# A change to a kernel

A Trainium2 kernel in Tile. Each change is traced through the code before it is run; then its result is given, and at the end why.

## The inputs

From the reference program:

~~~python
D_MODEL = 1024
BATCH = 1
SEQ = 1024
DEPTH = 1
D_MIX = D_MODEL
D_GM = D_MIX // 4
D_RG = D_MIX // 2
D_FT = D_MIX - D_GM - D_RG
GM_HEADS = 4
GM_HEAD_DIM = D_GM // GM_HEADS
GM_CHUNK = 128
RG_HEADS = 8
RG_HEAD_DIM = D_RG // RG_HEADS
RG_CONV = 4
RG_CONV_LEFT = 2
RG_C = 8.0
FT_GROUPS = 4
FT_GROUP_DIM = D_FT // FT_GROUPS
D_FF = 4 * D_MODEL
D_IN = 2 * D_GM + 2 * D_RG + D_FT
SPLITS = (D_GM, 2 * D_GM, 2 * D_GM + D_RG, 2 * D_GM + 2 * D_RG)
EPS = 1e-6
kernel_name = "hybrid_gmlp_rglru_fnet_encoder"
_drawn_inputs = setup_inputs
def setup_inputs(seed: int = 0) -> dict:
    key = jax.random.key(seed)
    ks = jax.random.split(key, 26)
    f32 = jnp.float32
    def nrm(k, shape, scale):
        return jax.random.normal(k, shape, f32) * scale
    def gain(k, shape):
        return 1.0 + 0.05 * jax.random.normal(k, shape, f32)
    u = jax.random.uniform(ks[17], (DEPTH, 2, RG_HEADS, RG_HEAD_DIM), f32, minval=0.9, maxval=0.999)
    a_base = u ** (1.0 / RG_C)
    rg_lam = jnp.log(a_base) - jnp.log1p(-a_base)
    return {
        "x": nrm(ks[0], (BATCH, SEQ, D_MODEL), 1.0),
        "c": nrm(ks[1], (BATCH, D_MODEL), 1.0),
        "w_ada": nrm(ks[2], (DEPTH, D_MODEL, 6 * D_MODEL), 0.5 * D_MODEL ** -0.5),
        "b_ada": nrm(ks[3], (DEPTH, 6 * D_MODEL), 0.01),
        "g_pre_mix": gain(ks[4], (DEPTH, D_MODEL)),
        "g_post_mix": gain(ks[5], (DEPTH, D_MODEL)),
        "w_in": nrm(ks[6], (DEPTH, D_MODEL, D_IN), D_MODEL ** -0.5),
        "gm_ln_g": gain(ks[7], (DEPTH, D_GM)),
        "gm_ln_b": nrm(ks[8], (DEPTH, D_GM), 0.01),
        "gm_w_s": nrm(ks[9], (DEPTH, GM_HEADS, GM_CHUNK, GM_CHUNK), GM_CHUNK ** -0.5),
        "gm_b_s": gain(ks[10], (DEPTH, GM_HEADS, GM_CHUNK)),
        "rg_conv_w": nrm(ks[11], (DEPTH, RG_CONV, D_RG), RG_CONV ** -0.5),
        "rg_conv_b": nrm(ks[12], (DEPTH, D_RG), 0.01),
        "rg_w_a": nrm(ks[13], (DEPTH, 2, RG_HEADS, RG_HEAD_DIM, RG_HEAD_DIM), RG_HEAD_DIM ** -0.5),
        "rg_b_a": nrm(ks[14], (DEPTH, 2, RG_HEADS, RG_HEAD_DIM), 0.01),
        "rg_w_x": nrm(ks[15], (DEPTH, 2, RG_HEADS, RG_HEAD_DIM, RG_HEAD_DIM), RG_HEAD_DIM ** -0.5),
        "rg_b_x": nrm(ks[16], (DEPTH, 2, RG_HEADS, RG_HEAD_DIM), 0.01),
        "rg_lam": rg_lam,
        "ft_w": nrm(ks[18], (DEPTH, FT_GROUPS, FT_GROUP_DIM, FT_GROUP_DIM), FT_GROUP_DIM ** -0.5),
        "ft_b": nrm(ks[19], (DEPTH, FT_GROUPS, FT_GROUP_DIM), 0.01),
        "g_mix_out": gain(ks[20], (DEPTH, D_MIX)),
        "w_out": nrm(ks[21], (DEPTH, D_MIX, D_MODEL), D_MIX ** -0.5),
        "g_pre_ff": gain(ks[22], (DEPTH, D_MODEL)),
        "g_post_ff": gain(ks[23], (DEPTH, D_MODEL)),
        "w_ff1": nrm(ks[24], (DEPTH, D_MODEL, D_FF), D_MODEL ** -0.5),
        "w_ff2": nrm(ks[25], (DEPTH, D_FF, D_MODEL), D_FF ** -0.5),
    }
def setup_inputs(seed=0):
    import zlib
    import numpy as np
    out = dict(_drawn_inputs(seed))
    spreads = {}
    factors = {'b_ada': 3.545,
     'g_pre_mix': 3.517,
     'g_post_mix': 3.531,
     'gm_ln_g': 33.548,
     'gm_ln_b': 64.0,
     'gm_b_s': 33.654,
     'rg_conv_b': 8.0,
     'rg_b_a': 64.0,
     'rg_b_x': 63.607,
     'ft_b': 39.466,
     'g_mix_out': 3.935,
     'g_pre_ff': 3.621,
     'g_post_ff': 3.984}
    for name, (base, spread) in spreads.items():
        noise = np.random.default_rng([zlib.crc32(name.encode()), seed]).standard_normal(out[name].shape)
        drawn = base * np.exp(spread * noise) if base else spread * noise
        out[name] = __import__('jax').numpy.asarray(drawn.astype(out[name].dtype))
    for name, factor in factors.items():
        out[name] = (out[name] * factor).astype(out[name].dtype)
    return out
~~~

## The kernel

This version passes the check below. Parts that the changes do not touch are left out, as marked.

~~~python
from contextlib import nullcontext
import concourse.bass as bass
import concourse.tile as tile
from concourse import mybir
from concourse._compat import with_exitstack
F32 = mybir.dt.float32
F32R = mybir.dt.float32r
AF = mybir.ActivationFunctionType
ALU = mybir.AluOpType
PSUM = bass.MemoryType.PSUM
MUL, ADD, SUB = ALU.mult, ALU.add, ALU.subtract
D = 1024
S = 1024
DFF = 4096
NK = 8
EPS = 1e-6
HALF = ((0, 512), (512, 1024))
PV = {}
_n = 0
for _name, _w in (("b_ada", 48), ("g_pre_mix", 8), ("g_post_mix", 8), ("g_pre_ff", 8), ("g_post_ff", 8),
                  ("g_mix_out", 8), ("conv_w", 16), ("conv_b", 4), ("b_a", 8), ("b_x", 8), ("lam", 8),
                  ("ft_b", 2), ("ln_g", 2), ("ln_b", 2)):
    PV[_name] = (_n, _w)
    _n += _w
NPV = _n
@with_exitstack
def trunk(ctx, tc, xT, c, pv, ident, w_ada, w_k, w_in, w_v, gates, k1, k2, k3, gmft, w_out, w_ff1, w_ff2, out):
    nc = tc.nc
    const = ctx.enter_context(tc.tile_pool(name="const", bufs=1))
    pool = ctx.enter_context(tc.tile_pool(name="pool", bufs=19))
    psum = ctx.enter_context(tc.tile_pool(name="psum", bufs=8, space=PSUM))
    dram = ctx.enter_context(tc.tile_pool(name="dram", bufs=1, space=bass.MemoryType.DRAM))
    V, A, G, T = nc.vector, nc.scalar, nc.gpsimd, nc.tensor
    def tt(name, dt=F32, n=1024):
        return pool.tile([128, n], dt, tag="t", name=name)
    def th(name, dt=F32, n=512):
        return pool.tile([128, n], dt, tag="h", name=name, bufs=9)
    def pb(name="pb"):
        return psum.tile([128, 512], F32, tag="b", name=name)
    def pa(name="pa"):
        return [pb(name), pb(name)]
    def act2(out, ps, func, **kw):
        for h, (a, b) in enumerate(HALF):
            A.activation(out=out[:, a:b], in_=ps[h], func=func, **kw)
    def ctile(name, n, dt=F32, bufs=1):
        return const.tile([128, n], dt, name=name, tag=name, bufs=bufs)
    pvt = ctile("pvt", NPV)
    idt = ctile("idt", 128)
    ones = ctile("ones", 128)
    eps = ctile("eps", 1)
    mod = ctile("mod", 48)
    ab = ctile("ab", 56)
    sp = ctile("sp", 64)
    HL = const.tile([128, 8, 2, 1024], F32R, name="HL", tag="HL")
    big = const.tile([128, 8, 1024], F32, name="big", tag="big")
    x1d = dram.tile([8, 128, 1024], F32, name="x1d", tag="x1d")
    a1, b1, a2, b2, g1, g2, bp1 = (ab[:, i * 8:i * 8 + 8] for i in range(7))
    def col(name, i, n=1):
        a = PV[name][0] + i
        return pvt[:, a:a + n]
    clock = [0.0]
    tasks = []
    busy = [False]
    class Task:
        def __init__(self, gen, delay):
            self.gen, self.at, self.done = gen, clock[0] + delay, False
            tasks.append(self)
        def step(self):
            busy[0] = True
            try:
                self.at = clock[0] + (next(self.gen) or 0.0)
            except StopIteration:
                self.done = True
                tasks.remove(self)
            busy[0] = False
    def spawn(gen, delay=0.0):
        return Task(gen, delay)
    def pump():
        if busy[0]:
            return
        n = 0
        while n < 64:
            due = [t for t in tasks if t.at <= clock[0]]
            if not due:
                return
            min(due, key=lambda t: t.at).step()
            n += 1
    def join(*ts):
        for t in ts:
            while not t.done:
                t.step()
    pe = [None]
    def behind():
        return tc.issue_after(pe[0]) if pe[0] is not None else nullcontext()
    def mm(o, w, x, start, stop, more=False):
        pe[0] = T.matmul(o, w, x, start=start, stop=stop, skip_group_check=more).ins
        n = 1
        for d in o.shape[1:]:
            n *= d
        clock[0] += n / 2400.0 * (4 if w.dtype == F32 else 1)
    def mm3(outs, wh, wl, xs, start, stop, more=False):
        n = len(outs)
        for i in range(n):
            mm(outs[i], wh, xs[i][0], start, False, more)
        for i in range(n):
            mm(outs[i], wh, xs[i][1], False, False, more)
        for i in range(n):
            mm(outs[i], wl, xs[i][0], False, stop, more)
        pump()
    def load(src, n=1024, name="raw", tag="r"):
        r = pool.tile([128, n], F32, tag=tag, name=name, bufs={"r": 4}.get(tag))
        nc.sync.dma_start(out=r, in_=src)
        return r
    def split(src, n=1024, hi=None, lo=None, eng=None):
        hi = tt("hi", F32R, n) if hi is None else hi
        lo = tt("lo", F32R, n) if lo is None else lo
        A.copy(hi, src)
        (eng or V).tensor_tensor(out=lo, in0=src, in1=hi, op=SUB)
        return hi, lo
    wlist = []
    for m in (0, 1, 4, 5):
        wlist.append((("in", m), w_in[m], G))
    for i in range(2):
        wlist.append((("v", i), w_v[i], G))
    for m in (6, 7):
        wlist.append((("in", m), w_in[m], G))
    KO = (6, 7, 0, 1, 2, 3, 4, 5)
    for k in KO:
        wlist.append((("out", k), w_out[k], G))
    for f in range(4):
        wlist.append((("1", f), w_ff1[f], V))
    for b in (0, 1):
        for f in (2 * b, 2 * b + 1):
            wlist.append((("2", f), w_ff2[f], V))
    for f in (30, 31):
        wlist.append((("2", f), w_ff2[f], V))
    windex = {key: i for i, (key, _, _) in enumerate(wlist)}
    wtile, wpos = {}, [0]
    def prep_to(i):
        while wpos[0] <= min(i, len(wlist) - 1):
            key, src, eng = wlist[wpos[0]]
            wtile[key] = split(load(src, tag="r"), eng=eng)
            wpos[0] += 1
    def want(key, ahead=2):
        prep_to(windex[key] + ahead)
        return wtile[key]
    def hx(k, a, b):
        return HL[:, k, 0, a:b], HL[:, k, 1, a:b]
    def rstd(ss, n, dst, w=512):
        c = w // 128
        with behind():
            for i in range(c):
                mm(dst[:, i:i + 1], ss[:, i * 128:(i + 1) * 128], ones[:, 0:1], True, True)
        sd = ctile("sd", 8, bufs=4)
        dg = ctile("dg", 512)
        A.activation(out=sd[:, 0:c], in_=dst[:, 0:c], func=AF.Sqrt, scale=1.0 / n, bias=eps)
        V.reciprocal(sd[:, 4:4 + c], sd[:, 0:c])
        V.tensor_tensor(out=dg[:, 0:w].rearrange("p (i j) -> p i j", i=c),
                        in0=idt.unsqueeze(1).to_broadcast([128, c, 128]),
                        in1=sd[:, 4:4 + c].unsqueeze(2).to_broadcast([128, c, 128]), op=MUL)
        yield 2.6
        with behind():
            mm(dst[:, 0:w], ones, dg[:, 0:w], True, True)
    def run(gen):
        for _ in gen:
            pass
    nc.sync.dma_start(out=pvt, in_=pv)
    cond = tt("cond")
    nc.sync.dma_start(out=cond, in_=c)
    G.memset(ones, 1.0)
    G.memset(eps, EPS)
    def load_x(hh, m):
        a, b = HALF[hh]
        nc.sync.dma_start(out=big[:, m:m + 2, a:b], in_=xT[m:m + 2, :, a:b].rearrange("m p s -> p m s"))
    for m in range(0, 8, 2):
        load_x(0, m)
        if m == 0:
            nc.sync.dma_start(out=idt, in_=ident)
    sg = tt("sg")
    A.activation(out=sg, in_=cond, func=AF.Tanh, scale=0.5)
    V.tensor_scalar(out=sg, in0=sg, scalar1=1.0, scalar2=0.5, op0=ADD, op1=MUL)
    V.tensor_tensor(out=cond, in0=cond, in1=sg, op=MUL)
    def xsum(hh, m, ss, eng):
        a, b = HALF[hh]
        for k in (m, m + 1):
            if k == 0:
                A.activation(out=ss, in_=big[:, k, a:b], func=AF.Square)
                continue
            sq = th("sq")
            A.activation(out=sq, in_=big[:, k, a:b], func=AF.Square)
            eng.tensor_tensor(out=ss, in0=ss, in1=sq, op=ADD)
    wr, ar, wka, wkb = {}, {}, {}, {}
    def stage_load(k):
        wr[k] = load(w_k[k], 768, "wkr", "r")
        ar[k] = (load(w_ada[8 + k], tag="t"), load(w_ada[k], tag="t"))
    def stage_mod(k):
        r1, r0 = ar.pop(k)
        G.tensor_tensor(out=r0, in0=r0, in1=cond, op=MUL)
        V.scalar_tensor_tensor(out=r1, in0=r1, scalar=1.0, in1=cond, op0=MUL, op1=MUL,
                               accum_out=mod[:, 8 + k:9 + k])
        V.scalar_tensor_tensor(out=a1[:, k:k + 1], in0=mod[:, 8 + k:9 + k], scalar=bp1[:, k:k + 1],
                               in1=col("g_pre_mix", k), op0=ADD, op1=MUL)
        raw = wr.pop(k)
        if k % 2 == 0:
            wka[k // 2] = tt("wka", F32R)
        wa, wb = wka[k // 2], tt("wkb", F32R)
        o = (k % 2) * 512
        split(raw[:, 0:256], 256, wa[:, o:o + 256], wa[:, o + 256:o + 512])
        split(raw[:, 256:768], 512, wb[:, 0:512], wb[:, 512:1024])
        wkb[k] = wb
        A.activation(out=r0, in_=r0, func=AF.Copy, accum_out=mod[:, k:k + 1])
        V.tensor_scalar(out=b1[:, k:k + 1], in0=mod[:, k:k + 1], scalar1=col("b_ada", k), scalar2=None, op0=ADD)
    def stage_h(k, hh, rx):
        a, b = HALF[hh]
        xk = big[:, k, a:b]
        V.scalar_tensor_tensor(out=xk, in0=xk, scalar=a1[:, k:k + 1], in1=rx[hh], op0=MUL, op1=MUL)
        A.activation(out=HL[:, k, 0, a:b], in_=xk, func=AF.Identity, bias=b1[:, k:k + 1])
        V.scalar_tensor_tensor(out=HL[:, k, 1, a:b], in0=xk, scalar=b1[:, k:k + 1], in1=HL[:, k, 0, a:b],
                               op0=ADD, op1=SUB)
    def kw(k, m):
        if m < 2:
            o = (k % 2) * 512 + m * 128
            return wka[k // 2][:, o:o + 128], wka[k // 2][:, o + 256:o + 384]
        o = (m - 2) * 128
        return wkb[k][:, o:o + 128], wkb[k][:, o + 512:o + 640]
    def stage_mm(k, hh, ps, ms):
        for m in ms:
            mm3([ps[m]], *kw(k, m), [hx(k, *HALF[hh])], k == 0, k == 7)
    rx = pa("rx")
    ss0 = th("ss")
    for m in range(0, 8, 2):
        xsum(0, m, ss0, V)
    stage_load(0)
    stage_load(1)
    V.tensor_scalar(out=bp1, in0=col("b_ada", 8, 8), scalar1=1.0, scalar2=None, op0=ADD)
    run(rstd(ss0, D, rx[0]))
    stage_mod(0)
    stage_h(0, 0, rx)
    stage_load(2)
    stage_mod(1)
    ss1 = th("ss")
    ps = [pb("zk%d" % i) for i in range(6)]
    def evac_z(m, ps, hh, eng):
        a, b = HALF[hh]
        src = ps[m]
        if eng is A:
            A.copy(big[:, 2 + m, a:b], src)
        else:
            V.tensor_copy(big[:, 2 + m, a:b], src)
    for k in range(8):
        stage_mm(k, 0, ps, range(6))
# ... lines 252 to 261 left out
        if k == 6:
            run(rstd(ss1, D, rx[1]))
    def consts():
        lam = col("lam", 0, 8)
        V.tensor_scalar(out=s0, in0=lam, scalar1=-1.0, scalar2=None, op0=MUL)
        V.tensor_tensor(out=s1, in0=lam, in1=s0, op=ALU.max)
        A.activation(out=s2, in_=s1, func=AF.Exp, scale=-1.0)
        V.tensor_scalar(out=s1, in0=s2, scalar1=2.0, scalar2=None, op0=ADD)
        V.reciprocal(s1, s1)
        V.tensor_tensor(out=s1, in0=s1, in1=s2, op=MUL)
        V.tensor_tensor(out=s2, in0=s1, in1=s1, op=MUL)
        V.tensor_scalar(out=s3, in0=s2, scalar1=2.0 / 19, scalar2=2.0 / 17, op0=MUL, op1=ADD)
# ... lines 274 to 276 left out
        V.tensor_tensor(out=s3, in0=s3, in1=s1, op=MUL)
        V.tensor_scalar(out=s0, in0=s0, scalar1=0.0, scalar2=None, op0=ALU.max)
        V.tensor_tensor(out=s3, in0=s3, in1=s0, op=ADD)
        V.tensor_scalar(out=m4, in0=s3, scalar1=-4.0, scalar2=None, op0=MUL)
        V.tensor_scalar(out=p2, in0=s3, scalar1=2.0, scalar2=None, op0=MUL)
        V.tensor_scalar(out=bah, in0=col("b_a", 0, 8), scalar1=0.5, scalar2=None, op0=MUL)
        V.tensor_scalar(out=bxh, in0=col("b_x", 0, 8), scalar1=0.5, scalar2=None, op0=MUL)
# ... lines 284 to 301 left out
    def ada(blk):
        r = load(w_ada[blk], tag="r")
        V.scalar_tensor_tensor(out=r, in0=r, scalar=1.0, in1=cond, op0=MUL, op1=MUL,
                               accum_out=mod[:, blk:blk + 1])
    def vec(dst, blk, gname, one):
        V.tensor_tensor(out=dst, in0=mod[:, blk:blk + 8], in1=col("b_ada", blk, 8), op=ADD)
        if one:
            V.tensor_scalar(out=dst, in0=dst, scalar1=1.0, scalar2=None, op0=ADD)
        if gname:
            V.tensor_tensor(out=dst, in0=dst, in1=col(gname, 0, 8), op=MUL)
    def ada_all():
        for blk in range(16, 48):
            ada(blk)
            yield 2.6
        vec(g1, 16, "g_post_mix", False)
        vec(b2, 24, None, False)
        vec(a2, 32, "g_pre_ff", True)
        vec(g2, 40, "g_post_ff", False)
    def z_mm(m, halves=(0, 1), p=None, ahead=2):
        wh, wl = want(("in", m), ahead)
        p = pa("z") if p is None else p
        for k in range(8):
            cs = slice(k * 128, k * 128 + 128)
            mm3([p[h] for h in halves], wh[:, cs], wl[:, cs],
                [hx(k, *HALF[h]) for h in halves], k == 0, k == 7)
        return p
    xr_t, xs_t = {}, {}
    def conv(t):
        z = big[:, 2 + t, :]
        xr = tt("xr")
        V.tensor_scalar(out=xr, in0=z, scalar1=col("conv_w", 8 + t), scalar2=col("conv_b", t), op0=MUL, op1=ADD)
        for k, (o0, o1, i0, i1) in ((0, (2, 1024, 0, 1022)), (1, (1, 1024, 0, 1023)), (3, (0, 1023, 1, 1024))):
            V.scalar_tensor_tensor(out=xr[:, o0:o1], in0=z[:, i0:i1], scalar=col("conv_w", k * 4 + t),
                                   in1=xr[:, o0:o1], op0=MUL, op1=ADD)
            yield 0.9
        xr_t[t] = xr
        xs_t[t] = split(xr)
    gs_t = {}
    def gate_w(t):
        gr = load(gates[t], 512, "graw")
        gs = tt("gs", F32R)
        split(gr, 512, gs[:, 0:512], gs[:, 512:1024])
        gs_t[t] = gs
    def rg(t):
        gs = gs_t.pop(t)
        xh, xl = xs_t.pop(t)
# ... lines 348 to 387 left out
        G.tensor_tensor(out=st[0][1], in0=st[0][1], in1=st[1][1], op=ADD)
# ... lines 389 to 405 left out
    def ysplit(k, hh):
        a, b = HALF[hh]
        split(big[:, k, a:b], 512, HL[:, k, 0, a:b], HL[:, k, 1, a:b])
# ... lines 409 to 425 left out
    def ft_fold(t):
        z = big[:, 6 + t, :]
        P = tt("pq")
        G.tensor_copy(P[:, 0:513:512], z[:, 0:513:512])
        G.tensor_tensor(out=P[:, 1:512], in0=z[:, 1:512], in1=z[:, 1023:512:-1], op=ADD)
        G.tensor_tensor(out=P[:, 513:1024], in0=z[:, 1:512], in1=z[:, 1023:512:-1], op=SUB)
        q = P[:, 512:1024]
        F = tt("fo")
        G.tensor_tensor(out=F[:, 0:256], in0=P[:, 0:256], in1=P[:, 512:256:-1], op=ADD)
        G.tensor_tensor(out=F[:, 256:512], in0=P[:, 0:256], in1=P[:, 512:256:-1], op=SUB)
        G.memset(F[:, 512:513], 0.0)
        G.tensor_tensor(out=F[:, 513:768], in0=q[:, 1:256], in1=q[:, 511:256:-1], op=SUB)
        G.tensor_tensor(out=F[:, 768:1023], in0=q[:, 1:256], in1=q[:, 511:256:-1], op=ADD)
# ... lines 439 to 443 left out
    def ft_g():
        gt = th("ftg")
        p = pb("gp")
        for t in range(2):
            for i in range(2):
                o = (t * 2 + i) * 128
                mm(p[:, o:o + 128], kt[2][:, 514 + i * 128:642 + i * 128], gm[:, 768 + t * 128:896 + t * 128],
                   True, True)
        A.copy(gt, p)
        return gt
    def ft_a(t, F, ex, gt):
        p = pa("fa")
        for j in range(8):
            o = (t * 2 + j // 4) * 128
            mm(p[j // 4][:, (j % 4) * 128:(j % 4) * 128 + 128], F[:, j * 128:j * 128 + 128], gt[:, o:o + 128], True, True)
            pump()
        q = pb("fx")
        mm(q[:, 0:128], ex, gt[:, t * 256:t * 256 + 128], True, True)
        at, ax = tt("at"), th("ax", F32, 128)
        act2(at, p, AF.Copy)
        A.copy(ax, q[:, 0:128])
        return at, ax
# ... lines 466 to 473 left out
        for dst, pairs in ((Es, ((ba[4], sinE[0]), (ba[5], sinE[1]))),
                           (Ec, ((ba[0], cosE[0]), (ba[1], cosE[1]), (ax, cosE[2]))),
                           (Os, ((ba[6], sinO[0]), (ba[7], sinO[1]))),
                           (Oc, ((ba[2], cosO[0]), (ba[3], cosO[1])))):
# ... lines 478 to 486 left out
        V.scalar_tensor_tensor(out=y[:, 0:513:2], in0=Ec, scalar=b, in1=Es, op0=ADD, op1=SUB)
        V.scalar_tensor_tensor(out=y[:, 514:1024:2], in0=Ec[:, 255:0:-1], scalar=b, in1=Es[:, 255:0:-1], op0=ADD, op1=ADD)
        V.scalar_tensor_tensor(out=y[:, 1:512:2], in0=Oc, scalar=b, in1=Os, op0=ADD, op1=SUB)
        V.scalar_tensor_tensor(out=y[:, 513:1024:2], in0=Oc[:, ::-1], scalar=b, in1=Os[:, ::-1], op0=ADD, op1=ADD)
    def rg_all():
        for t in range(4):
            if t + 1 < 4:
                gate_w(t + 1)
                nxt = conv(t + 1)
            else:
                nxt = iter(())
            for w in rg(t):
                yield w
                next(nxt, None)
            for w in nxt:
                yield w
# ... lines 503 to 519 left out
    F = [ft_fold(t) for t in range(2)]
    for t in range(1):
        act2(big[:, t, :], z_mm(t, ahead=1), AF.Copy)
    FA = [ft_a(t, *F[t], gt) for t in range(2)]
# ... lines 524 to 535 left out
        A.activation(out=big[:, t, :], in_=big[:, t, :], func=AF.Gelu_apprx_tanh)
    for t in range(2):
        A.activation(out=graw[t], in_=graw[t], func=AF.Gelu_apprx_tanh)
        V.tensor_tensor(out=big[:, 2 + t, :], in0=big[:, 2 + t, :], in1=graw[t], op=MUL)
# ... lines 540 to 546 left out
    def vchunk(n):
        return vs[n // 4][:, (n % 4) * 256:(n % 4) * 256 + 256]
    def lnorm():
# ... lines 550 to 552 left out
        mv3 = mv.rearrange("p (n k) -> p n k", k=2)
        A.activation(out=rsv[:, 0:8], in_=mv3[:, :, 1], func=AF.Sqrt, bias=eps)
        yield 0.1
        V.reciprocal(rsv[:, 0:8], rsv[:, 0:8])
        V.scalar_tensor_tensor(out=rsv[:, 8:16], in0=mv3[:, :, 0], scalar=-1.0, in1=rsv[:, 0:8], op0=MUL, op1=MUL)
        for n in range(8):
            V.tensor_scalar(out=vchunk(n), in0=vchunk(n), scalar1=rsv[:, n:n + 1], scalar2=rsv[:, 8 + n:9 + n],
                            op0=MUL, op1=ADD)
            yield 0.4
    tln = spawn(lnorm(), 0.0)
    pump()
    tgf = [spawn(norm_group((6, 7), 256), 1.0)]
    def smix():
        tg = th("tg", F32, 256)
        p = pb("rw")
        for h in range(4):
            q = (h % 2) * 64
            mm(p[q:q + 64, (h // 2) * 128:(h // 2) * 128 + 128], ones[:, 0:64], wsT[:, h * 128:h * 128 + 128],
               True, True)
        for t in range(2):
            cs = slice(t * 128, t * 128 + 128)
            V.scalar_tensor_tensor(out=tg[:, cs], in0=p[:, cs], scalar=col("ln_b", t), in1=bsb[:, cs],
                                   op0=MUL, op1=ADD)
        out = []
        for t in range(2):
            p = pa("sp")
            for n in range(8):
                for h in (2 * t, 2 * t + 1):
                    q = (h % 2) * 64
                    mm(p[n // 4][q:q + 64, (n % 4) * 128:(n % 4) * 128 + 128], vchunk(n)[:, h * 64:h * 64 + 64],
                       wsT[:, h * 128:h * 128 + 128], True, True)
                pump()
            s = tt("sg")
            for h, (a, b) in enumerate(HALF):
                V.scalar_tensor_tensor(out=s[:, a:b].rearrange("p (n q) -> p n q", n=4),
                                       in0=p[h].rearrange("p (n q) -> p n q", n=4), scalar=col("ln_g", t),
                                       in1=tg[:, t * 128:t * 128 + 128].unsqueeze(1).to_broadcast([128, 4, 128]),
                                       op0=MUL, op1=ADD)
            out.append(s)
        return out
    def gate(t, p, halves):
        a, b = HALF[halves[0]][0], HALF[halves[-1]][1]
        g = th("gg", F32, b - a)
        for h in halves:
            A.activation(out=g[:, HALF[h][0] - a:HALF[h][1] - a], in_=p[h], func=AF.Gelu_apprx_tanh)
        y = big[:, 2 + t, a:b]
        V.tensor_tensor(out=y, in0=y, in1=g, op=MUL)
    pz = [pa("z"), pa("z")]
    for t in range(2):
        z_mm(6 + t, (0,), pz[t])
        gate(2 + t, pz[t], (0,))
    join(tln)
    sgt = smix()
    for t in range(2):
        V.tensor_tensor(out=big[:, t, :], in0=big[:, t, :], in1=sgt[t], op=MUL)
    tgf.append(spawn(norm_group((0, 1), 256), 2.0))
    def norm_rg(hh):
        a, b = HALF[hh]
        s = th("gss")
        for j, k in enumerate((2, 3, 4, 5)):
            if j == 0:
                A.activation(out=s, in_=big[:, k, a:b], func=AF.Square)
            else:
                q = th("gsq")
                A.activation(out=q, in_=big[:, k, a:b], func=AF.Square)
                V.tensor_tensor(out=s, in0=s, in1=q, op=ADD)
        yield 2.6
        rp = pb("grs")
        yield from rstd(s, 512, rp)
        for k in (2, 3, 4, 5):
            yk = big[:, k, a:b]
            V.scalar_tensor_tensor(out=yk, in0=yk, scalar=col("g_mix_out", k), in1=rp, op0=MUL, op1=MUL)
            ysplit(k, hh)
    tn0 = spawn(norm_rg(0), 0.6)
    for t in range(2):
        z_mm(6 + t, (1,), pz[t])
        gate(2 + t, pz[t], (1,))
    join(*tgf)
    for k in KO[0:4]:
        ysplit(k, 0)
    for k in KO[0:4]:
        ysplit(k, 1)
    tn1 = spawn(norm_rg(1), 0.6)
    osum = {}
    def o_evac(m, hh, p):
        a, b = HALF[hh]
        A.copy(big[:, m, a:b], p)
        if m == 0:
            osum[hh] = th("os")
            A.activation(out=osum[hh], in_=p, func=AF.Square)
        else:
            q = th("oq")
            A.activation(out=q, in_=p, func=AF.Square)
            V.tensor_tensor(out=osum[hh], in0=osum[hh], in1=q, op=ADD)
    def proj(hh, outer, late):
        a, b = HALF[hh]
        n = 4 if outer else 0
        ps = [pb("op%d" % i) for i in range(n)]
        for j, k in enumerate(KO if outer else ()):
            if j == 4:
                join(*late)
            wh, wl = want(("out", k))
            for m in range(n):
                cs = slice(m * 128, m * 128 + 128)
                mm3([ps[m]], wh[:, cs], wl[:, cs], [hx(k, a, b)], j == 0, j == 7)
        for m in range(n):
            o_evac(m, hh, ps[m])
        for m in range(n, 8):
            q = pb("op")
            cs = slice(m * 128, m * 128 + 128)
            for j, k in enumerate(KO):
                wh, wl = wtile["out", k]
                mm3([q], wh[:, cs], wl[:, cs], [hx(k, a, b)], j == 0, j == 7)
            o_evac(m, hh, q)
    def load_half(src, m, hh):
        a, b = HALF[hh]
        xh = pool.tile([128, 512], F32, tag="y", name="xh", bufs=6)
        nc.sync.dma_start(out=xh, in_=src[m][:, a:b])
        return xh
    def resid(hh):
        a, b = HALF[hh]
        r1 = pb("r1")
        yield from rstd(osum[hh], D, r1)
        s = th("xs")
        for m in range(8):
            o = big[:, m, a:b]
            V.scalar_tensor_tensor(out=o, in0=o, scalar=g1[:, m:m + 1], in1=r1, op0=MUL, op1=MUL)
            V.tensor_tensor(out=o, in0=o, in1=load_half(xT, m, hh), op=ADD)
            nc.scalar.dma_start(out=x1d[m][:, a:b], in_=o)
            if m == 0:
                A.activation(out=s, in_=o, func=AF.Square)
            else:
                q = th("xq")
                A.activation(out=q, in_=o, func=AF.Square)
                V.tensor_tensor(out=s, in0=s, in1=q, op=ADD)
            yield 2.1
        yield 2.0
        r2 = pb("r2")
        yield from rstd(s, D, r2)
        for m in range(8):
            o = big[:, m, a:b]
            u = th("u2")
            V.scalar_tensor_tensor(out=u, in0=o, scalar=a2[:, m:m + 1], in1=r2, op0=MUL, op1=MUL)
            A.activation(out=HL[:, m, 0, a:b], in_=u, func=AF.Identity, bias=b2[:, m:m + 1])
            V.scalar_tensor_tensor(out=HL[:, m, 1, a:b], in0=u, scalar=b2[:, m:m + 1], in1=HL[:, m, 0, a:b],
                                   op0=ADD, op1=SUB)
            yield 1.2
    proj(0, True, (tn0,))
    join(tn1, tad)
    tr0 = spawn(resid(0), 0.5)
    proj(1, False, ())
    join(tr0)
    ft = {}
    def ff1(f, halves, ahead=2):
        wh, wl = want(("1", f), ahead)
        p = {h: pb("f1") for h in halves}
        a, b = HALF[halves[0]][0], HALF[halves[-1]][1]
        if len(halves) == 2:
            hi, lo = tt("fh", F32R), tt("fl", F32R)
            for h in halves:
                ft[f, h] = (hi[:, HALF[h][0]:HALF[h][1]], lo[:, HALF[h][0]:HALF[h][1]])
            ft[f] = (hi, lo)
        else:
            hl = tt("fhl", F32R)
            hi, lo = ft[f, halves[0]] = hl[:, 0:512], hl[:, 512:1024]
        for k in range(8):
            cs = slice(k * 128, k * 128 + 128)
            mm3([p[h] for h in halves], wh[:, cs], wl[:, cs],
                [hx(k, *HALF[h]) for h in halves], k == 0, k == 7)
        r = tt("fr", F32, b - a)
        for h in halves:
            A.activation(out=r[:, HALF[h][0] - a:HALF[h][1] - a], in_=p[h], func=AF.Relu)
        A.activation(out=hi, in_=r, func=AF.Square)
        V.tensor_tensor(out=r, in0=r, in1=r, op=MUL)
        V.tensor_tensor(out=lo, in0=r, in1=hi, op=SUB)
    def ff2(b, halves, first, ahead=2):
        fs = (2 * b, 2 * b + 1)
        ws = [want(("2", f), ahead) for f in fs]
        for m in range(8):
            p = {h: pb("f2") for h in halves}
            cs = slice(m * 128, m * 128 + 128)
            for j, f in enumerate(fs):
                mm3([p[h] for h in halves], ws[j][0][:, cs], ws[j][1][:, cs],
                    [ft[f, h] for h in halves], j == 0, j == 1)
            for h in halves:
                acc = big[:, m, HALF[h][0]:HALF[h][1]]
                if first:
                    V.tensor_copy(acc, p[h])
                else:
                    V.tensor_tensor(out=acc, in0=acc, in1=p[h], op=ADD)
    order = [None]
    def hlsplit(raw, eng, name):
        t = tt(name, F32R)
        with tc.issue_after(order[0]) if order[0] is not None else nullcontext():
            order[0] = A.copy(t[:, 0:512], raw).ins
        eng.tensor_tensor(out=t[:, 512:1024], in0=raw, in1=t[:, 0:512], op=SUB)
        return t[:, 0:512], t[:, 512:1024]
    def comb(x, y, op, eng, name):
        t = th(name)
        eng.tensor_tensor(out=t, in0=x, in1=y, op=op)
        return t
    hT = {}
    def h_comb(p):
        def raw(k, h):
            t = th("hr")
            a, b = HALF[h]
            G.tensor_tensor(out=t, in0=HL[:, k, 0, a:b], in1=HL[:, k, 1, a:b], op=ADD)
            return t
        b11, b12 = raw(p, 0), raw(p, 1)
        T1 = comb(b12, b11, SUB, V, "hT")
# ... lines 763 to 769 left out
        hT["M6", p] = hlsplit(T2, V, "hc")
        dst = HL[:, p, 0, 512:1024], HL[:, p, 1, 512:1024]
        A.copy(dst[0], T4)
        V.tensor_tensor(out=dst[1], in0=T4, in1=dst[0], op=SUB)
        hT["M4", p] = dst
        hT["M1", p] = hx(p, 0, 512)
        hT["M2", p] = hx(4 + p, 0, 512)
        hT["M3", p] = hx(4 + p, 512, 1024)
    O1 = ("M1", "M2", "M6", "M5", "M7", "M4", "M3")
    O2 = ("M2", "M1", "M4", "M5", "M7", "M3", "M6")
    class FF1:
        def __init__(self, b):
            self.b, self.S, self.W = b, {}, {}
        def load(self):
            b = self.b
            wa, wb = (load(w_ff1[f]) for f in (2 * b, 2 * b + 1))
            self.a = wa[:, 0:512], wa[:, 512:1024], wb[:, 0:512], wb[:, 512:1024]
        def prep(self, i):
            a11, a12, a21, a22 = self.a
            S, q = self.S, O1[i]
            if q == "M6":
                S[1] = comb(a21, a22, ADD, G, "S1")
                S[2] = comb(S[1], a11, SUB, G, "S2")
            raw = {"M1": lambda: a11, "M2": lambda: a12, "M4": lambda: a22, "M5": lambda: S[1],
                   "M6": lambda: S[2], "M7": lambda: comb(a11, a21, SUB, G, "S3"),
                   "M3": lambda: comb(a12, S[2], SUB, V, "S4")}[q]()
            self.W[q] = hlsplit(raw, G, "wc")
        def step(self, i):
            q = O1[i]
            if i == 0:
                self.y = [pool.tile([128, 512], F32, tag="y", name="y", bufs=6) for _ in range(4)]
            c11, c12, c21, c22 = self.y
            first = q != "M2"
            if first:
                self.p = pb("f1")
                if q == "M5":
                    self.p5 = self.p
            p = self.p
            wh, wl = self.W.pop(q)
            for k in range(4):
                cs = slice(k * 128, k * 128 + 128)
                mm3([p], wh[:, cs], wl[:, cs], [hT[q, k]], first and k == 0, k == 3, not first)
            if q == "M1":
                A.copy(c21, p)
            elif q == "M2":
                A.activation(out=c11, in_=p, func=AF.Relu)
                A.activation(out=c11, in_=c11, func=AF.Square)
            elif q == "M6":
                V.tensor_tensor(out=c21, in0=c21, in1=p, op=ADD)
            elif q == "M5":
                V.tensor_tensor(out=c12, in0=c21, in1=p, op=ADD)
            elif q == "M7":
                V.tensor_tensor(out=c21, in0=c21, in1=p, op=ADD)
                V.tensor_tensor(out=c22, in0=c21, in1=self.p5, op=ADD)
            elif q == "M4":
                V.tensor_tensor(out=c21, in0=c21, in1=p, op=SUB)
                self.act(c21)
            else:
                V.tensor_tensor(out=c12, in0=c12, in1=p, op=ADD)
                self.act(c12)
                self.act(c22)
                ya_t[self.b] = self.y
        def act(self, c):
            A.activation(out=c, in_=c, func=AF.Relu)
            A.activation(out=c, in_=c, func=AF.Square)
    class FF2:
        def __init__(self, b):
            self.b, self.S, self.W, self.X = b, {}, {}, {}
        def load(self):
            b = self.b
            ra, rb = (load(w_ff2[f]) for f in (2 * b, 2 * b + 1))
            self.a = ra[:, 0:512], rb[:, 0:512], ra[:, 512:1024], rb[:, 512:1024]
        def prep(self, i):
            a11, a12, a21, a22 = self.a
            S, q = self.S, O2[i]
            if q == "M5":
                S[1] = comb(a21, a22, ADD, G, "S1")
            if q == "M3":
                S[2] = comb(S[1], a11, SUB, G, "S2")
            raw = {"M1": lambda: a11, "M2": lambda: a12, "M4": lambda: a22, "M5": lambda: S[1],
                   "M6": lambda: S[2], "M7": lambda: comb(a11, a21, SUB, G, "S3"),
                   "M3": lambda: comb(S[2], a12, SUB, V, "S4")}[q]()
            self.W[q] = hlsplit(raw, G, "wc")
        def xprep(self, i):
            b11, b12, b21, b22 = ya_t[self.b]
            S, q = self.S, O2[i]
            if q == "M4":
                S["T1"] = comb(b12, b11, SUB, V, "T1")
                S["T2"] = comb(b22, S["T1"], SUB, V, "T2")
            raw = {"M1": lambda: b11, "M2": lambda: b21, "M3": lambda: b22, "M5": lambda: S["T1"],
                   "M6": lambda: S["T2"], "M4": lambda: comb(S["T2"], b21, SUB, V, "T4"),
                   "M7": lambda: comb(b22, b12, SUB, V, "T3")}[q]()
            self.X[q] = hlsplit(raw, V, "xc")
        def step(self, i):
            q = O2[i]
            first = q not in ("M1", "M5", "M3")
            if first:
                self.p = [pb("f2") for _ in range(4)]
            ps = self.p
            wh, wl = self.W.pop(q)
            x = self.X.pop(q)
            for m in range(4):
                cs = slice(m * 128, m * 128 + 128)
                mm3([ps[m]], wh[:, cs], wl[:, cs], [x], first, True, not first)
            for m in range(4):
                acc, op = {"M2": (big[:, 4 + m, 0:512], SUB), "M1": (big[:, m, 0:512], ADD),
                           "M4": (big[:, 4 + m, 0:512], SUB), "M5": (big[:, 4 + m, 512:1024], ADD),
                           "M7": (big[:, 4 + m, 0:512], ADD), "M3": (big[:, m, 512:1024], ADD),
                           "M6": (big[:, 4 + m, 0:512], ADD)}[q]
                V.tensor_tensor(out=acc, in0=acc, in1=ps[m], op=op)
    ya_t = {}
    def last(b, lo, hi):
        fs = (2 * b, 2 * b + 1)
        ws = [want(("2", f)) for f in fs]
        n = hi - lo
        sm = th("fs", F32, n)
        for m in range(8):
            p = pb("f3")[:, 0:n]
            cs = slice(m * 128, m * 128 + 128)
            for j, f in enumerate(fs):
                mm3([p], ws[j][0][:, cs], ws[j][1][:, cs], [(ft[f][0][:, lo:hi], ft[f][1][:, lo:hi])], j == 0, j == 1)
            acc = big[:, m, lo:hi]
            V.tensor_tensor(out=acc, in0=acc, in1=p, op=ADD)
            if m == 0:
                A.activation(out=sm, in_=acc, func=AF.Square)
            else:
                q = th("fq", F32, n)
                A.activation(out=q, in_=acc, func=AF.Square)
                V.tensor_tensor(out=sm, in0=sm, in1=q, op=ADD)
        return sm
    def finish(sm, lo, hi):
        n = hi - lo
        xin = []
        for m in range(0, 8, 2):
            xh = tt("xh", F32, 2 * n).rearrange("p (m s) -> p m s", m=2)
            nc.sync.dma_start(out=xh, in_=x1d[m:m + 2, :, lo:hi].rearrange("m p s -> p m s"))
            xin.append(xh)
        r = pb("r3")
        yield from rstd(sm, D, r, n)
        for m in range(8):
            o = big[:, m, lo:hi]
            V.scalar_tensor_tensor(out=o, in0=o, scalar=g2[:, m:m + 1], in1=r[:, 0:n], op0=MUL, op1=MUL)
            (G if m % 3 == 1 else V).tensor_tensor(out=o, in0=o, in1=xin[m // 2][:, m % 2, :], op=ADD)
            if m % 2 == 1:
                nc.sync.dma_start(out=out[m - 1:m + 1, :, lo:hi].rearrange("m p s -> p m s"),
                                  in_=big[:, m - 1:m + 1, lo:hi])
            yield 0.9
    tr1 = spawn(resid(1), 0.5)
    for f in range(4):
        ff1(f, (0,), min(2, 3 - f))
    ff2(0, (0,), True, 1)
    ff2(1, (0,), False, 0)
    join(tr1)
    def h_all():
        for p in range(4):
            h_comb(p)
            yield 4.0
    B0 = 2
    b1s = {b: FF1(b) for b in range(B0, 16)}
    b2s = {b: FF2(b) for b in range(B0, 15)}
    b1s[B0].load()
    for f in range(4):
        ff1(f, (1,))
    th_ = spawn(h_all(), 0.0)
    ff2(0, (1,), True)
    ff2(1, (1,), False)
    join(th_)
    for m in range(4):
        V.tensor_tensor(out=big[:, m, 512:1024], in0=big[:, 4 + m, 512:1024], in1=big[:, m, 512:1024], op=SUB)
        V.tensor_tensor(out=big[:, 4 + m, 512:1024], in0=big[:, 4 + m, 512:1024], in1=big[:, 4 + m, 0:512], op=SUB)
        V.tensor_tensor(out=big[:, 4 + m, 0:512], in0=big[:, 4 + m, 0:512], in1=big[:, m, 0:512], op=SUB)
    OFF, LEAD, XLEAD, LOAD = 3.0, 4.0, 3.0, 8.0
    ev = []
    for b in range(B0, 16):
        t0 = 14.0 * (b - B0)
        if b > B0:
            ev.append((t0 - LOAD, b1s[b].load, ()))
        for i in range(7):
            ev.append((t0 + 2 * i - LEAD, b1s[b].prep, (i,)))
            ev.append((t0 + 2 * i, b1s[b].step, (i,)))
        if b < 15:
            t0 += 14.0 + OFF
            ev.append((t0 - LOAD, b2s[b].load, ()))
            for i in range(7):
                ev.append((t0 + 2 * i - LEAD, b2s[b].prep, (i,)))
                ev.append((t0 + 2 * i - XLEAD, b2s[b].xprep, (i,)))
                ev.append((t0 + 2 * i, b2s[b].step, (i,)))
    for _, fn, args in sorted(ev, key=lambda e: e[0]):
        fn(*args)
    for j, f in enumerate((30, 31)):
        hi, lo = tt("fh", F32R), tt("fl", F32R)
        for h, (a, b) in enumerate(HALF):
            split(ya_t[15][2 * j + h], 512, hi[:, a:b], lo[:, a:b])
        ft[f] = (hi, lo)
    for m in range(4):
        V.tensor_tensor(out=big[:, 4 + m, 0:512], in0=big[:, 4 + m, 0:512], in1=big[:, m, 0:512], op=ADD)
    for m in range(4):
        G.tensor_tensor(out=big[:, 4 + m, 512:1024], in0=big[:, 4 + m, 512:1024], in1=big[:, 4 + m, 0:512], op=ADD)
        G.tensor_tensor(out=big[:, m, 512:1024], in0=big[:, 4 + m, 512:1024], in1=big[:, m, 512:1024], op=SUB)
    tf = None
    for lo, hi in ((0, 512), (512, 768), (768, 1024)):
        sm = last(15, lo, hi)
        if tf is not None:
            join(tf)
        tf = spawn(finish(sm, lo, hi), 0.6)
    join(tf)
def _layout(inp):
    import numpy as np
    f = lambda n: np.asarray(inp[n])
    cols = lambda v: v.reshape(-1, 128).T
    dt = f("x").dtype
    pv = np.concatenate([
        cols(f("b_ada")[0]), cols(f("g_pre_mix")[0]), cols(f("g_post_mix")[0]), cols(f("g_pre_ff")[0]),
        cols(f("g_post_ff")[0]), cols(f("g_mix_out")[0]), cols(f("rg_conv_w")[0].reshape(-1)),
        cols(f("rg_conv_b")[0]), cols(f("rg_b_a")[0].reshape(-1)), cols(f("rg_b_x")[0].reshape(-1)),
        cols(f("rg_lam")[0].reshape(-1)), cols(f("ft_b")[0].reshape(-1)), cols(f("gm_ln_g")[0]),
        cols(f("gm_ln_b")[0])], axis=1)
    w_in = f("w_in")[0]
    wi = w_in.reshape(8, 128, 14, 128).transpose(2, 1, 0, 3).reshape(14, 128, 1024)[:8]
    wv = w_in[:, 256:512].reshape(2, 4, 128, 256).transpose(0, 2, 1, 3).reshape(2, 128, 1024)
    gates = np.zeros((4, 128, 2, 2, 128), dt)
    for j, n in enumerate(("rg_w_a", "rg_w_x")):
        w = f(n)[0].reshape(2, 4, 2, 64, 64)
        for e in range(2):
            gates[:, e * 64:e * 64 + 64, :, j, e * 64:e * 64 + 64] = w[:, :, e].transpose(1, 2, 0, 3)
    gates = gates.reshape(4, 128, 512)
    ftw = np.zeros((128, 2, 128), dt)
    w = f("ft_w")[0].reshape(2, 2, 64, 64)
    for e in range(2):
        ftw[e * 64:e * 64 + 64, :, e * 64:e * 64 + 64] = w[:, e].transpose(1, 0, 2)
    bs = np.repeat(f("gm_b_s")[0].reshape(2, 2, 1, 128), 64, axis=2).reshape(2, 128, 128).transpose(1, 0, 2)
    gmft = np.concatenate([f("gm_w_s")[0].transpose(2, 0, 1).reshape(128, 512), bs.reshape(128, 256),
                           ftw.reshape(128, 256)], axis=1)
    tw = 2 * np.pi / S
    t = np.arange(128)[:, None]
    p = np.arange(257)[None, :]
    o = 2 * np.arange(256)[None, :] + 1
    c2 = np.zeros((128, 257))
    c2[0] = 1.0 - 2.0 * (np.arange(257) % 2)
    k1 = np.concatenate([np.cos(tw * (2 * p * t % S)), np.cos(tw * (2 * p * (t + 128) % S)), c2], axis=1)
    u = np.arange(64)
    ang = 2 * np.pi * (u[:, None] * u[None, :] % 64) / 64
    ch = np.zeros((128, 2, 128))
    for e in range(2):
        ch[e * 64:e * 64 + 64, 0, e * 64:e * 64 + 64] = np.cos(ang) / 256
        ch[e * 64:e * 64 + 64, 1, e * 64:e * 64 + 64] = np.sin(ang) / 256
    k2 = np.concatenate([np.sin(tw * (2 * p * t % S)), np.sin(tw * (2 * p * (t + 128) % S)), ch.reshape(128, 256)], axis=1)
    k3 = np.concatenate([np.cos(tw * (o * t % S)), np.cos(tw * (o * (t + 128) % S)),
                         np.sin(tw * (o * (t + 1) % S)), np.sin(tw * (o * (t + 129) % S))], axis=1)
    f32 = np.float32
    return {
        "xT": f("x")[0].T.reshape(8, 128, 1024),
        "c": np.broadcast_to(f("c")[0], (128, 1024)),
        "pv": pv,
        "ident": np.eye(128, dtype=f32),
        "w_ada": f("w_ada")[0].T.reshape(48, 128, 1024),
        "w_k": w_in[:, 1024:].reshape(8, 128, 768),
        "w_in": wi,
        "w_v": wv,
        "gates": gates,
        "k1": k1.astype(f32), "k2": k2.astype(f32), "k3": k3.astype(f32),
        "gmft": gmft,
        "w_out": f("w_out")[0].reshape(8, 128, 1024),
        "w_ff1": f("w_ff1")[0].reshape(8, 128, 32, 128).transpose(2, 1, 0, 3).reshape(32, 128, 1024),
        "w_ff2": f("w_ff2")[0].reshape(32, 128, 1024),
    }
def kernel(**inputs):
# ... lines 1037 to 1041 left out
    for name, a in _layout(inputs).items():
        a = np.ascontiguousarray(a)
        arrays[f"in_{name}_dram"] = a
        args.append(nc.dram_tensor(f"in_{name}_dram", a.shape, mybir.dt.from_np(a.dtype), kind="ExternalInput").ap())
    args.append(nc.dram_tensor("out_0_dram", (8, 128, 1024), F32, kind="ExternalOutput").ap())
    with tile.TileContext(nc) as tc:
        trunk(tc, *args)
    r = run_bass_kernel_spmd(nc, [arrays], core_ids=[0])
    o = r.results[0]["out_0_dram"].reshape(1024, 1024)
    return np.ascontiguousarray(o.T)[None]
~~~

## The check

Each version is built for the chip and then run in the instruction-level simulator with its race detector on. The run must end, and the outputs must be finite and agree with the reference within bounds. A version can fail by a data race, a semaphore race, a deadlock, NaN or inf, wrong values, a read of memory that it has not written, or a refusal by the build. The simulator fills memory that was never written with NaN and refuses most reads of bytes that still belong to an earlier tile. Tile gives a tile its slot at its first write; tiles of one tag take their slots in the order in which the code first writes them, while other ready work may be reordered; a deadlock over slots is found when the kernel is built.

## Change 1, to the kernel above

~~~diff
--- before.py
+++ after.py
@@ -108,7 +108,7 @@
             mm(outs[i], wl, xs[i][0], False, stop, more)
         pump()
     def load(src, n=1024, name="raw", tag="r"):
-        r = pool.tile([128, n], F32, tag=tag, name=name, bufs={"r": 4}.get(tag))
+        r = pool.tile([128, n], F32, tag=tag, name=name, bufs={"r": 3}.get(tag))
         nc.sync.dma_start(out=r, in_=src)
         return r
     def split(src, n=1024, hi=None, lo=None, eng=None):
~~~

### Trace

1. The single hunk, in `load`: tag "r" of `pool` goes from 4 slots to 3. A slot is [128, 1024] fp32, 4 KiB per partition, so SBUF use falls by 4 KiB. No shape, index, PSUM bank or instruction changes. Users of "r": `wr[k]`, `prep_to`, `ada`, `gate_w`, `FF1.load`, `FF2.load`.

2. The test for each user: tiles of one tag are first written in code order, so a cycle forms if a load needs a slot whose release waits on work that depends on that load or a later one, directly or through another tag.

3. `stage_load`: `wr[0]`, `wr[1]` are loaded, `stage_mod(0)` splits `wr[0]`, then `stage_load(2)` comes. Two are live at once in the printed lines. Lines 252 to 261, 284 to 301, 389 to 405 and 503 to 546 are partly or wholly left out and may hold more loads.

4. `prep_to`: `split(load(src, tag="r"), eng=eng)` reads the tile at once; `ada` and `gate_w` do likewise. Each holds one slot until the "t" tiles for the split are granted, and later loads queue behind it. One slot suffices here.

5. The event list, with u = b − 2 and t0 = 14u. `FF1(b).load` is at t0−8, prep i at t0+2i−4, step i at t0+2i. `wa` = (a11, a12), `wb` = (a21, a22). Order O1: M1, M2, M6, M5, M7, M4, M3. The last `wb` read is prep 5, `"M4": lambda: a22`, at t0+6. The last `wa` read is prep 6, `comb(a12, S[2], SUB, V, "S4")`, at t0+8.

6. FF2(b) has base t0+17: load at t0+9, prep i at t0+13+2i, step i at t0+17+2i. a11, a21 lie in `ra`; a12, a22 lie in `rb`. Order O2: M2, M1, M4, M5, M7, M3, M6. The last `ra` read is prep 4, `comb(a11, a21, ...)` at t0+21, or prep 5, `S[2] = comb(S[1], a11, SUB, G, "S2")` at t0+23; the latter is later. The last `rb` read is also prep 5, `comb(S[2], a12, ...)`.

7. Timeline. wa2, wb2 are loaded early, freed at 8 and 6. wa3, wb3 load at 6 and are freed at 22 and 20. ra2, rb2 load at 9, freed at 23. wa4, wb4 load at 20, freed at 36 and 34. ra3, rb3 load at 23; the stable sort puts FF2(2) prep 5 at 23 first. Write order: wa3, wb3, ra2, rb2, wa4, wb4, ra3, rb3.

8. With 4 slots: at 20 the live tiles are wa3, ra2, rb2 and wa4 takes wb3's slot; wb4 waits for wa3 (22). Six tiles overlap nominally in places, so waiting forward in code order already happens; depth decides the outcome.

9. With 3 slots: wa3, wb3 and ra2 can all be held once wa2 is freed at 8. Does rb2 get a slot in time? It needs wa3, wb3 or ra2 released. ra2 needs S1 = `comb(a21, a22)` before S2 reads a11, and S1 reads rb2, so ra2 cannot go first. wa3 needs S[2], and its prep 6 comes last. The earliest is wb3, released by FF1(3) prep 5 (time 20), whose `hlsplit` does `A.copy(t[:, 0:512], raw)` from a22.

10. Does that prep depend on rb2? FF2(2) prep 0 at time 13 is M2: `hlsplit(a12, G, "wc")` with a12 = `rb[:, 0:512]`. It creates `t = tt(name, F32R)`, tag "t", first written by `A.copy` reading rb2. FF1(3) prep 5 at time 20 creates a later "t" tile. Tiles of tag "t" are first written in code order, so the time-20 copy follows the time-13 copy. The code also chains them: `with tc.issue_after(order[0])` puts every `hlsplit` copy behind the previous one on ScalarE.

11. The other exit, wa3: prep 1 (time 12) precedes 13, but S2 at 14, S3 at 18 and S4 at 22 read it. S4 reads S[2], an "h" tile. Tag "h" in code order, among others: S1, S2 (14), then T1 = `comb(b12, b11)` of FF2(2) xprep 2 (18), S3 (18), S1 of FF2(2) prep 3 (19), S4 (22). The time-19 S1 reads rb2, and S4 is first written after it. So wa3 cannot be released before rb2 lands either.

12. The cycle: the rb2 load waits for a slot; wb3's release waits on the copy at 20, behind the copy at 13, which reads rb2; wa3's release waits on S4, behind the S1 that reads rb2; ra2's release waits on S2, which needs that S1. With 4 slots wa3, wb3, ra2, rb2 fit together, which accounts for the constant 4.

13. Weighing: fewer slots add waits but no unordered access. The slot cycle at FF2(2).load holds on every schedule and rests on printed lines. The forecast is a deadlock over "r" slots, found at build.

Verdict before the run: it deadlocks (chance of passing: 3 in 100).

### Result

The version deadlocked.

~~~text
DeadlockException: Deadlock detected!
Tile raw_3587 (needed by I-3588, InstDMACopy from kernel.py::112) is waiting for a slot of tag 'r' of pool 'pool' (bufs=3); all of that tag's slots are held by raw_3561, raw_3563, raw_3585.
If the tiles on a line above must be live at the same time, raise bufs= for their tag or give some of them another tag.
  line 1047, in kernel: with tile.TileContext(nc) as tc:
~~~

## Trying a fix

Steps 9 to 12 found it: raw_3587, needed by I-3588, matches `rb` of FF2(2); likely raw_3561 and raw_3563 are FF1(3)'s `wa` and `wb`, raw_3585 is `ra`. One of the four must leave "r"; `wb`, with the shortest use, fits two "h" slots.

~~~diff
--- before.py
+++ after.py
@@ -783,7 +783,12 @@
         def load(self):
             b = self.b
-            wa, wb = (load(w_ff1[f]) for f in (2 * b, 2 * b + 1))
-            self.a = wa[:, 0:512], wa[:, 512:1024], wb[:, 0:512], wb[:, 512:1024]
+            wa = load(w_ff1[2 * b])
+            self.a = [wa[:, 0:512], wa[:, 512:1024]]
         def prep(self, i):
+            if i == 0:
+                for c, d in HALF:
+                    t = th("wh")
+                    nc.sync.dma_start(out=t, in_=w_ff1[2 * self.b + 1][:, c:d])
+                    self.a.append(t)
             a11, a12, a21, a22 = self.a
             S, q = self.S, O1[i]
~~~

Only `wa`, `ra` and `rb` now meet in the three "r" slots. The next `wa` can wait for the old one's last read at time 22, before its own first use at 24. The `wb` halves occupy two "h" slots from prep 0 to preps 4 and 5; counted in code order, about eight of nine are live at the peak. SBUF does not grow. The risk is a cycle through "h" or "t" that this count misses. Chance of passing: 85 in 100.

The patched version passed the check.

The run confirms that the four-way meeting on "r" is gone and that no "h" or "t" cycle arises; the patched version was not run on a chip. The patch cures the fault and keeps three slots, giving up the early load: the `wb` halves now start four units before their first read, not eight. "One of the four must leave" is too strong: a tile could also be released between its reads and loaded again, which is untested. "about eight of nine" recounts to six. Halving `ra` or `rb` is another place, untested.

## Why change 1 failed

The rule comes from the code and the message: a tag needs as many slots as tiles that must be live together, here four. The fourth slot protected these lines before the change. Even there, one load in each period of 14 found the tag full in code order. The first is `wb` of `FF1(4)` at 20, which gets the slot freed at 22 and is first read at 28.

On a chip. The build stops while the instructions are being ordered, so no program exists and nothing reaches a chip.

The trace in hindsight. The forecast was right, and steps 9 to 12 decided it.

Step 8 is false in "Six tiles overlap nominally". In code order the most is five, at time 20: wa3, ra2, rb2, wa4 and wb4, because the last read of wb3 precedes that load.

Step 4 is false for `ada` in "until the "t" tiles for the split are granted". `ada` has no split and works in place on `r`.

Step 3 left open whether the omitted lines hold more loads. The patched version passed with three slots and changed only `FF1`, so the other users of "r", in those lines too, get by with three.

To carry over. When `bufs` of a tag is lowered, list its tiles in write order with each first and last read. For every load that finds the tag full, check that some holder's last use does not stand behind a use of the waiting tile or of a later tile of that tag, by any route, such as data, an `issue_after` chain, or another tag's write order or slots.
